# A change to a kernel

A Trainium2 kernel in raw Bass for eight cores. Each change is traced through the code before it is run; then its result is given, and at the end why.

## The inputs

From the reference program:

~~~python
D_MODEL = 2048
BATCH = 16
SEQ = 256
DEPTH = 1
DEC_BATCH = 4
DEC_SEQ = 2048
PAST_LEN = 256
GRID_W = 64
ATT_HEAD_DIM = 64
V_HEAD_DIM = 2 * ATT_HEAD_DIM
ATT_WIDTH = D_MODEL // 2
N_ATT_HEADS = ATT_WIDTH // V_HEAD_DIM
QK_WIDTH = N_ATT_HEADS * 2 * ATT_HEAD_DIM
SGU_WIDTH = D_MODEL // 2
SGU_GROUP_DIM = 128
N_SGU_GROUPS = SGU_WIDTH // SGU_GROUP_DIM
CHUNK = 128
MIX_WIDTH = ATT_WIDTH + SGU_WIDTH
IN_WIDTH = 2 * QK_WIDTH + ATT_WIDTH + 2 * SGU_WIDTH
D_FF = 4 * D_MODEL
Q_BLOCK = 128
ROPE_BASE = 10000.0
EPS = 1e-6
kernel_name = "hybrid_diffattn_sgu_dit_step"
def setup_inputs(seed: int = 0) -> dict:
    key = jax.random.key(seed)
    ks = jax.random.split(key, 24)
    f32 = jnp.float32
    nrm = lambda k, s, sc: jax.random.normal(k, s, f32) * sc
    L, D = DEPTH, D_MODEL
    return {
        "x_prompt": nrm(ks[0], (BATCH, SEQ, D), 1.0),
        "x_sample": nrm(ks[1], (DEC_BATCH, DEC_SEQ, D), 1.0),
        "cache_k": nrm(ks[2], (DEC_BATCH, L, PAST_LEN, N_ATT_HEADS, 2, ATT_HEAD_DIM), 1.0),
        "cache_v": nrm(ks[3], (DEC_BATCH, L, PAST_LEN, N_ATT_HEADS, V_HEAD_DIM), 1.0),
        "c": nrm(ks[4], (DEC_BATCH, D), 1.0),
        "c_ctx": nrm(ks[5], (D,), 1.0),
        "w_ada": nrm(ks[6], (L, D, 6 * D), 0.5 * D ** -0.5),
        "b_ada": nrm(ks[7], (L, 6 * D), 0.02),
        "norm1_w": 1.0 + nrm(ks[8], (L, D), 0.02),
        "norm2_w": 1.0 + nrm(ks[9], (L, D), 0.02),
        "w_in": nrm(ks[10], (L, D, IN_WIDTH), D ** -0.5),
        "q_norm_w": 1.0 + nrm(ks[11], (L, ATT_HEAD_DIM), 0.02),
        "k_norm_w": 1.0 + nrm(ks[12], (L, ATT_HEAD_DIM), 0.02),
        "lambda_q1": nrm(ks[13], (L, ATT_HEAD_DIM), 0.1),
        "lambda_k1": nrm(ks[14], (L, ATT_HEAD_DIM), 0.1),
        "lambda_q2": nrm(ks[15], (L, ATT_HEAD_DIM), 0.1),
        "lambda_k2": nrm(ks[16], (L, ATT_HEAD_DIM), 0.1),
        "subln_w": 1.0 + nrm(ks[17], (L, V_HEAD_DIM), 0.02),
        "sgu_norm_w": 1.0 + nrm(ks[18], (L, SGU_WIDTH), 0.02),
        "w_s": nrm(ks[19], (L, N_SGU_GROUPS, CHUNK, CHUNK), CHUNK ** -0.5),
        "b_s": 1.0 + nrm(ks[20], (L, N_SGU_GROUPS, CHUNK), 0.01),
        "w_o": nrm(ks[21], (L, MIX_WIDTH, D), MIX_WIDTH ** -0.5),
        "w_ff1": nrm(ks[22], (L, D, D_FF), D ** -0.5),
        "w_ff2": nrm(ks[23], (L, D_FF, D), D_FF ** -0.5),
    }
~~~

## The kernel

This version passes the check below. Parts that the changes do not touch are left out, as marked.

~~~python
import heapq
import math
from collections import deque
import numpy as np
import concourse.bass as bass
import concourse.mybir as mybir
from concourse.bass_utils import run_bass_kernel_spmd
F32 = mybir.dt.float32
BF16 = mybir.dt.bfloat16
AF = mybir.ActivationFunctionType
ALU = mybir.AluOpType
AX = mybir.AxisListType
D = 2048
# ... lines 14 to 17 left out
K = 1024
SB = 16512
# ... lines 20 to 26 left out
ADA_SLACK = 2000.0
# ... lines 28 to 46 left out
class Pool:
    def __init__(self, S, items=()):
        self.S = S
        self.free = deque(items)
        self.want = []
        self.held = set()
    def give(self, x):
        for r in self.want:
            if r[0] == "fix" and x in r[2]:
                r[2].discard(x)
                if not r[2]:
                    self.want.remove(r)
                    self.S.wake(r[3], None)
                return
        self.free.append(x)
        self.serve()
    def serve(self):
        while self.free:
            best = None
            for r in self.want:
                if r[0] == "any" and (best is None or r[1] < best[1]):
                    best = r
            if best is None:
                return
            self.want.remove(best)
            self.S.wake(best[3], self.free.popleft())
    def ask(self, th):
        self.S.seq += 1
        self.want.append(("any", (th.prio, self.S.seq), None, th))
        self.serve()
    def ask_fixed(self, th, items):
        missing = set(items)
        for x in items:
            if x in self.free:
                self.free.remove(x)
                missing.discard(x)
        if not missing:
            self.S.wake(th, None)
        else:
            self.want.append(("fix", 0, missing, th))
class Thread:
    __slots__ = ("gen", "prio", "end")
class Sched:
    def __init__(self, nc):
# ... lines 91 to 101 left out
        self.bank = [dict() for _ in range(8)]
# ... lines 103 to 113 left out
        self.mode = None
# ... lines 115 to 119 left out
    def sbuf(self, name, shape, dt, off):
        h = self.nc.alloc_sbuf_tensor_at(name, list(shape), dt, offset=off)
        a = h[:]
        size = 2 if dt == BF16 else 4
        row = int(np.prod(shape[1:]))
        assert off % 32 == 0 and off + row * size <= SBEND, (name, off)
        self.tens[a.tensor.name] = ("s", off, row, size)
        return a
# ... lines 128 to 131 left out
    def banks_of(self, ap):
        size = 2 if ap.dtype == BF16 else 4
        row = 16384 // size
        lo = ap.offset % row
        hi = lo + sum(st * (n - 1) for st, n in ap.ap[1:])
        return range(lo * size // 2048, hi * size // 2048 + 1)
    def grans(self, ap):
        key = (ap.tensor.name, ap.offset, ap.ap)
        g = self.cache.get(key)
        if g is None:
            kind, off, row, size = self.tens[ap.tensor.name]
# ... lines 143 to 153 left out
            lo = (off + offs * size) // 4
            hi = (off + (offs + inner) * size + 3) // 4
# ... lines 156 to 160 left out
    def add(self, eng, fn, reads=(), writes=(), key=None, dr=(), dw=()):
        dma = key is not None
        deps = set()
        sr, sw, banks = [], [], set()
        for a in reads:
            if self.tens[a.tensor.name][0] == "p":
                banks.update(self.banks_of(a))
            else:
                sr.append(self.grans(a))
        for a in writes:
            if self.tens[a.tensor.name][0] == "p":
                banks.update(self.banks_of(a))
            else:
                sw.append(self.grans(a))
        raw = set()
        for g in sr:
            raw.update(np.unique(self.lw[g]).tolist())
        for g in sw:
            raw.update(np.unique(self.lw[g]).tolist())
            for e in ENGS:
                if e != "pe" or eng != "pe" or dma:
                    deps.update(np.unique(self.lr[e][g]).tolist())
        if self.dreads and sw:
            keep = []
            for g, n in self.dreads:
                hit = any(np.intersect1d(g, w, assume_unique=True).size for w in sw if w[0] <= g[-1] and g[0] <= w[-1])
                if hit:
                    deps.add(n)
                else:
                    keep.append((g, n))
            self.dreads = keep
        for b in banks:
            for e, n in self.bank[b].items():
                if e != eng:
                    deps.add(n)
        for k in dr:
            st = self.dram.get(k)
            if st:
                raw.add(st[0])
        for k in dw:
            st = self.dram.get(k)
            if st:
                deps.add(st[0])
                deps.update(st[1])
        if dma and key in self.dlast:
            deps.add(self.dlast[key])
        deps.discard(0)
        raw.discard(0)
        need = []
        for i in deps | raw:
# ... lines 211 to 260 left out
        for g in sw:
# ... lines 262 to 264 left out
        for b in banks:
            self.bank[b][eng] = i
        for k in dr:
            self.dram.setdefault(k, [0, []])[1].append(i)
        for k in dw:
# ... lines 270 to 274 left out
    def post(self, eng, cost, emit, lat, mode=None, nbytes=0, prio=None):
# ... lines 276 to 284 left out
        _, _, ev, cost, emit, lat, mode, nbytes = heapq.heappop(self.q[eng])
# ... lines 286 to 312 left out
    def dma_plan(self):
# ... lines 314 to 318 left out
        left = min(self.rings[k][0][0] / v for k, v in sh.items())
# ... lines 320 to 327 left out
        self.at(max(left, 0.0), tick)
    def wake(self, th, val):
        self.at(0, lambda: self.step(th, val))
    def spawn(self, gen, prio):
        th = Thread()
        th.gen, th.prio, th.end = gen, prio, Ev()
        self.live += 1
        self.wake(th, None)
        return th.end
    def step(self, th, val):
        while True:
# ... lines 339 to 362 left out
            left = [e for e in y if not e.done]
# ... lines 364 to 383 left out
    def mm(self, ops, mode="full", cost=None, prio=None):
# ... lines 385 to 411 left out
    def act(self, out, in_, func, bias=0.0, scale=1.0, accum=None):
        rd = [in_] + [x for x in (bias, scale) if not isinstance(x, float)]
# ... lines 414 to 417 left out
    def acts(self, ops, cost, table=()):
        def emit():
            if table:
                self.nc.scalar.preload_act_table_set(table[0])
            for out, in_, func, bias, scale in ops:
                rd = [in_] + [x for x in (bias, scale) if not isinstance(x, float)]
                self.add("act", lambda e: e.activation(out=out, in_=in_, func=func, bias=bias, scale=scale), reads=rd, writes=[out])
# ... lines 425 to 429 left out
    def tt(self, out, a, b, op, eng="dve"):
        if eng == "any":
            eng = self.pick({"dve": self.cdve((out, a, b), count(a), two=True), "pool": 150 + 2.5 * count(a)})
        cost = self.cdve((out, a, b), count(a), two=True) if eng == "dve" else 150 + 2.5 * count(a)
        return self.post(eng, cost, lambda: self.add(eng, lambda e: e.tensor_tensor(out=out, in0=a, in1=b, op=op),
                                                     reads=[a, b], writes=[out]), LAT[eng])
    def ts(self, out, a, s1, s2, op0, op1=ALU.bypass):
        rd = [a] + [x for x in (s1, s2) if x is not None and not isinstance(x, float)]
        kw = {} if s2 is None else {"op1": op1}
        return self.post("dve", self.cdve((out, a), count(a), scal=len(rd) - 1), lambda: self.add(
            "dve", lambda e: e.tensor_scalar(out=out, in0=a, scalar1=s1, scalar2=s2, op0=op0, **kw), reads=rd, writes=[out]), LAT["dve"])
    def affine(self, out, a, scale, bias):
        n = count(a)
        e = self.pick({"act": self.cact(n, 2 if bias is not None and scale is not None else 1), "dve": self.cdve((out, a), n, scal=2)})
        if scale is None:
            if e == "act":
                return self.act(out, a, AF.Identity, bias=bias)
            return self.ts(out, a, bias, None, ALU.add)
# ... lines 448 to 451 left out
        if bias is None:
            return self.ts(out, a, scale, None, ALU.mult)
        return self.ts(out, a, scale, bias, ALU.mult, ALU.add)
    def stt(self, out, a, s, b, op0, op1, accum=None):
        rd = [a, b] + ([s] if not isinstance(s, float) else [])
        kw = {} if accum is None else {"accum_out": accum}
        return self.post("dve", (140 + count(a)) / 0.96 + (85 if accum is not None else 0), lambda: self.add(
            "dve", lambda e: e.scalar_tensor_tensor(out=out, in0=a, scalar=s, in1=b, op0=op0, op1=op1, **kw),
            reads=rd, writes=[out] + ([accum] if accum is not None else [])), LAT["dve"])
    def copy(self, out, a, eng="any"):
        if eng == "any":
            eng = self.pick({"act": self.cact(count(a)), "dve": self.cdve((out, a), count(a))})
        if eng == "act":
            return self.act(out, a, AF.Copy)
        return self.post("dve", self.cdve((out, a), count(a)), lambda: self.add(
            "dve", lambda e: e.tensor_copy(out=out, in_=a), reads=[a], writes=[out]), LAT["dve"])
    def red(self, out, a):
        return self.post("dve", (140 + count(a)) / 0.96, lambda: self.add(
            "dve", lambda e: e.tensor_reduce(out=out, in_=a, axis=AX.X, op=ALU.add), reads=[a], writes=[out]), LAT["dve"])
    def recip(self, out, a):
        return self.post("dve", 200.0, lambda: self.add("dve", lambda e: e.reciprocal(out=out, in_=a), reads=[a], writes=[out]), LAT["dve"])
    def memset(self, a, v):
        return self.post("dve", (70 + count(a)) / 0.96, lambda: self.add("dve", lambda e: e.memset(a, v), writes=[a]), LAT["dve"])
    def load(self, out, src, key, cast=False, dr=(), prio=None, parts=1):
        if parts > 1:
            n = out.shape[1] // parts
            left = [parts]
            ev = Ev()
            def one():
                left[0] -= 1
                if not left[0]:
                    ev.fire()
            for i in range(parts):
                self.load(out[:, i * n:(i + 1) * n], src[:, i * n:(i + 1) * n], "%s_%d" % (key, i), cast, dr, prio).then(one)
            return ev
        eng = "pool" if cast else "sp"
        nb = 128 * count(src) * 4 if src.ap[0][1] == 128 else 4 * int(np.prod([n for _, n in src.ap]))
        return self.post(eng, 600.0 if cast else 450.0, lambda: self.add(
            eng, lambda e: e.dma_start(out=out, in_=src), writes=[out], key=key, dr=dr), 0, nbytes=nb, prio=prio)
    def store(self, dst, in_, key, dw=(), prio=None, rows=128):
        nb = rows * count(in_) * (2 if in_.dtype == BF16 else 4)
        return self.post("sp", 450.0, lambda: self.add(
            "sp", lambda e: e.dma_start(out=dst, in_=in_), reads=[in_], key=key, dw=dw), 0, nbytes=nb, prio=prio)
    def turn(self, out, in_, key, sbuf_src=True, dr=(), prio=None):
        n = count(out)
        return self.post("sp", 300.0 + 1.7 * n, lambda: self.add(
            "sp", lambda e: e.dma_start_transpose(out=out, in_=in_), reads=[in_] if sbuf_src else [], writes=[out], key=key, dr=dr),
# ... lines 499 to 505 left out
    return int(np.prod([n for _, n in ap.ap[1:]]))
def bview(ap, dims):
    return bass.AP(ap.tensor, ap.offset, [list(ap.ap[0])] + [list(d) for d in dims])
def flat(ap):
    n = len(ap.shape)
    if n == 2:
        return ap
    names = "abcd"[:n - 1]
    return ap.rearrange("p %s -> p (%s)" % (" ".join(names), " ".join(names)))
def build_program():
    nc = bass.Bass("TRN2", target_bir_lowering=False)
    def din(name, shape):
        return nc.dram_tensor(name, list(shape), F32, kind="ExternalInput").ap()
    def dout(name, shape):
        return nc.dram_tensor(name, list(shape), F32, kind="ExternalOutput").ap()
# ... lines 521 to 523 left out
    wa0 = din("wa0", [8, 128, 8192]); wa1 = din("wa1", [32, 128, 4096])
    bcol = din("bcol", [128, 4, 16, 2]); brow = din("brow", [16, 16, 32])
# ... lines 526 to 535 left out
    gsc = nc.dram_tensor("gsc", [2, 2, D], F32).ap()
    gpart = nc.dram_tensor("gpart", [2, 8, 4, 2, 256], F32).ap()
    attd = nc.dram_tensor("attd", [12, 128, 8, 128], BF16).ap()
    x1d = nc.dram_tensor("x1d", [12, 128, D], F32).ap()
    def xrows(tt):
        return xp[tt * 128:(tt + 1) * 128, :] if tt < 4 else xs[(tt - 4) * 128:(tt - 3) * 128, :]
    def yrows(tt):
        return yp[tt * 128:(tt + 1) * 128, :] if tt < 4 else ys[(tt - 4) * 128:(tt - 3) * 128, :]
    S = Sched(nc)
    PS = S.psum("ps")
    PSB = PS.bitcast(BF16)
    banks = Pool(S, range(8))
    def bank(j):
        return PS[:, j * 512:(j + 1) * 512]
    def bank16(j):
        return PSB[:, j * 1024:(j + 1) * 1024]
    o = [0]
    def const(name, shape, dt=F32):
        size = int(np.prod(shape[1:])) * (2 if dt == BF16 else 4)
        a = S.sbuf(name, shape, dt, SB + o[0])
        o[0] += (size + 31) // 32 * 32
        return a
    identb = const("identb", [128, 128], BF16)
    scT = const("scT", [128, 16, 32], BF16)
    A1 = const("A1", [128, 16, 2]); S1 = const("S1", [128, 16, 2])
    A2 = const("A2", [128, 16, 2]); S2 = const("S2", [128, 16, 2])
    nw_t = const("nw_t", [128, 2, 16, 2]); bcol_t = const("bcol_t", [128, 4, 16, 2])
    sel_t = const("sel_t", [128, 2]); subw = const("subw", [128, 128]); sgw = const("sgw", [128, 8])
    qkw_t = const("qkw_t", [128, 4, 64])
# ... lines 565 to 576 stand in the diff
    def hts(kc, tt, n=1):
        if tt < 12:
            return hT[:, kc, tt * 128:(tt + n) * 128]
        return hO[:, kc, (tt - 12) * 128:(tt - 12 + n) * 128]
    wring = [S.sbuf("wr%d" % i, [128, 16, 256], BF16, SB + (94 + 8 * i) * K) for i in range(3)]
    SLOT = 28864
    b0 = SB + 118 * K
    KT, QT, VV = [], [], []
    for i in range(2):
        b = b0 + i * SLOT
        KT.append(S.sbuf("KT%d" % i, [128, 22, 2, 128], BF16, b))
        QT.append(S.sbuf("QT%d" % i, [128, 12, 2, 128], BF16, b + 11264))
        VV.append(S.sbuf("VV%d" % i, [128, 22, 2, 130], BF16, b + 11264 + 6144))
    slot1 = b0 + SLOT
    z1 = b0 + 2 * SLOT
    p1 = z1 + 16 * K
    sqs = Pool(S, [S.sbuf("sq%d" % i, [128, 512], F32, z1 + i * 2048) for i in range(2)])
    t1s = Pool(S, [S.sbuf("t1", [128, 512], F32, z1 + 4096)])
    t2s = Pool(S, [S.sbuf("t2", [128, 512], F32, z1 + 6144)])
    kr = [S.sbuf("kr%d" % i, [128, 512], BF16, z1 + 8192 + i * 1024) for i in range(8)]
    krs = Pool(S, range(8))
    Pt = [S.sbuf("P%d" % i, [128, 2, 1024], BF16, p1 + i * 4096) for i in range(3)]
    Ps = Pool(S)
    modl = S.sbuf("modl", [128, 256], F32, p1 + 12 * K)
    ots = Pool(S, [S.sbuf("ot%d" % i, [128, 256], F32, p1 + (13 + i) * K) for i in range(2)])
    on = [S.sbuf("on%d" % i, [128, 256], BF16, p1 + 15 * K + i * 512) for i in range(4)]
    ons = Pool(S, range(4))
    ada = [S.sbuf("ada%d" % i, [128, 16, 512], BF16, b) for i, b in enumerate((SB + 62 * K, SB + 78 * K, b0))]
    adas = Pool(S, range(3))
    xt = [S.sbuf("xt%d" % i, [128, D], F32, b) for i, b in enumerate((p1, p1 + 8 * K, slot1))]
    xts = Pool(S, range(3))
    xn = [S.sbuf("xn%d" % i, [128, D], BF16, slot1 + (8 + 4 * i) * K) for i in range(5)]
    xns = Pool(S, range(5))
# ... lines 610 to 616 left out
    def evs(n):
        return [Ev() for _ in range(n)]
    def link(op, ev):
        op.then(ev.fire)
        return op
# ... lines 622 to 624 left out
    ada_ev, xev, xnev, raw_ev = [evs(4) for _ in range(8)], evs(20), evs(20), evs(EARLY)
    mod_ev, h_ev = evs(4), evs(4)
# ... lines 627 to 630 left out
    def loads0():
        def ada_load(u):
            j = yield adas
            adabuf[u] = j
            for i in range(4):
                c = slice(i * 2048, (i + 1) * 2048)
                link(S.load(flat(ada[j])[:, c], wa0[u][:, c], "big%d_%d" % (j, i), cast=True), ada_ev[u][i])
        def w_load(i):
            link(S.load(flat(wring[i]), wqkv[i], "wr%d" % i, cast=True, parts=4), W0["qkv"[i]])
        yield from ada_load(0)
        link(S.load(identb, ident, "ident", cast=True), ident_ev)
        yield from ada_load(1)
        w_load(0)
        yield from ada_load(2)
        w_load(1)
        for u in range(3, 8):
            yield from ada_load(u)
# ... lines 648 to 651 left out
    def loads1():
        yield link(S.load(cT_t, cT, "cT"), Ev())
        S.memset(epsc, EPS)
        a = S.memset(scT, 0.0)
        yield S.act(cE_t, cT_t, AF.Exp, scale=-1.0)
        yield S.act(cE_t, cE_t, AF.Ln, bias=1.0)
        yield [a, S.act(cE_t, cE_t, AF.Exp, scale=-1.0)]
        yield link(S.tt(scT[:, :, 0:2], cT_t, cE_t, ALU.mult), sc_ev)
    def x_loads():
        def one(tt):
# ... lines 662 to 664 left out
            link(S.load(xt[j], xrows(tt), "x%s%d" % ("q" if q else "", j), cast=q), xev[tt])
        for tt in range(2):
            yield from one(tt)
        yield [S.load(bcol_t, bcol, "bcol"), S.load(nw_t, nwc, "nwc"), S.load(sel_t, selsum, "sel")]
        const_ev.fire()
        for tt in range(2, EARLY):
            yield from one(tt)
        ops = [S.load(qkw_t, qkw, "qkw"), S.load(lam_t, lamv, "lamv"), S.load(subw, sublnw, "subw"), S.load(sgw, sgunw, "sgw"),
               S.load(tab_c, rcos, "rcos"), S.load(tab_s, rsin, "rsin")]
        S.spawn(tables(ops), 28)
        yield adabuf_ev
        for tt in range(EARLY, 20):
            yield from one(tt)
    def tables(ops):
        yield ops
        done = []
        for (dst, src, n, w) in ((cosq, tab_c, 8, 0), (cosk, tab_c, 16, 2), (sinq, tab_s, 8, 1), (sink, tab_s, 16, 3)):
            done.append(S.tt(dst, src[:, 0:n, :], qkw_t[:, w:w + 1, :].to_broadcast([128, n, 64]), ALU.mult))
        done.append(S.ts(subw, subw, 1.0 - LAM_INIT, None, ALU.mult))
        yield [S.tt(lam_p[:, j, :], lam_t[:, 2 * j, :], lam_t[:, 2 * j + 1, :], ALU.mult) for j in range(2)]
# ... lines 685 to 688 left out
        yield S.ts(neglam, neglam, -LAM_INIT, None, ALU.add)
# ... lines 690 to 692 left out
    def ada_mm(W, b, n, ks=range(16)):
        return S.mm([(b[32 * (kc % 4):32 * (kc % 4) + 32, 0:n], scT[:, kc, :], W[:, kc, :], kc < 4, kc >= 12) for kc in ks],
                    mode="col", cost=0.108 * n * len(ks))
    def ada_cols(mod, b, n, ch, k0, which):
        m = n // 128
        yield S.mm([(b[:, i * 2:i * 2 + 2], mod[:, i * 128:(i + 1) * 128], sel_t, i == 0, i == m - 1) for i in range(m)],
                   mode="f32", cost=110.0 * m)
        src = b[:, 0:2 * m].rearrange("p (k r) -> p k r", r=2)
        bc = bcol_t[:, 2 * which + ch, k0:k0 + m, :]
        A, B = (A1, S1) if which == 0 else (A2, S2)
        if ch == 0:
            yield S.tt(B[:, k0:k0 + m, :], src, bc, ALU.add)
        else:
            yield S.tt(modc[:, 0:m, :], src, bc, ALU.add)
            yield S.stt(A[:, k0:k0 + m, :], modc[:, 0:m, :], 1.0, nw_t[:, which, k0:k0 + m, :], ALU.add, ALU.mult)
    def ada0():
        yield [sc_ev, const_ev]
        for u in range(8):
            j = yield banks
            for i in range(4):
                yield ada_ev[u][i]
                op = ada_mm(ada[adabuf[u]], bank(j), 512, range(4 * i, 4 * i + 4))
# ... lines 715 to 726 left out
        yield S.act(xn[j], xt[b], AF.Square, accum=st[:, 0:1])
# ... lines 728 to 755 left out
    def late_group(t0, n):
        yield xnev[t0:t0 + n] + [mod_ev[3]]
        r = 0 if t0 < 4 else 1
        ends = []
# ... lines 760 to 784 left out
    def chain_qk(b, kind, t0, p, op):
# ... lines 786 to 805 left out
        if t0 < 4:
# ... lines 807 to 815 left out
            if kind == "k":
                kf = yield t2s
                for hf in range(2):
                    ops.append(S.tt(bview(kf[:, hf * 16:hf * 16 + 1], ((64, 8), (32, 2), (1, 16))),
                                    bview(sq[:, hf * 32:hf * 32 + 1], ((64, 8), (16, 2), (1, 16))),
                                    bview(qkw_t[:, wi, hf * 32:hf * 32 + 1], ((0, 8), (16, 2), (1, 16))), ALU.mult))
            yield ops
            sqs.give(sq)
            if kind == "k":
                S.store(sk[t0 * 128:(t0 + 2) * 128, p * 256:(p + 1) * 256].rearrange("(t p) n -> p t n", p=128),
                        kf.rearrange("p (t n) -> p t n", t=2), "sk").then(lambda: t2s.give(kf))
        else:
            sqs.give(sq)
            if not early:
                kj = yield krs
                yield S.tt(g8(kr[kj]), g8(z), rb, ALU.mult)
                banks.give(b)
# ... lines 833 to 839 left out
    def rope(zn, kind, ti, rb=None):
# ... lines 841 to 843 left out
        ops = [S.tt(bview(t1, ((256, 2), (64, 4), (1, 64))), bview(zn, ((256, 2), (64, 4), (1, 64))),
                    bview(ct[:, ti, :], ((64, 2), (0, 4), (1, 64))), ALU.mult)]
        d3 = ((256, 2), (64, 4), (1, 32))
        for hf in range(2):
            ops.append(S.tt(bview(t2[:, hf * 32:hf * 32 + 1], d3), bview(zn[:, 32 - hf * 32:33 - hf * 32], d3),
                            bview(sn[:, ti, hf * 32:hf * 32 + 1], ((64, 2), (0, 4), (1, 32))), ALU.mult))
        yield ops
        if rb is None:
            yield S.tt(zn, t1, t2, ALU.add, eng="any")
        else:
            yield S.tt(t1, t1, t2, ALU.add, eng="any")
            yield S.tt(zn.rearrange("p (g d) -> p g d", d=64), t1.rearrange("p (g d) -> p g d", d=64), rb, ALU.mult)
        t1s.give(t1)
        t2s.give(t2)
    def chain_v(b, t0, p, op):
# ... lines 859 to 863 left out
        if t0 < 4:
            vf = yield t2s
            yield S.copy(vf, bank(b))
            banks.give(b)
            yield S.copy(dst, v4(vf))
        else:
            yield S.copy(dst, v4(bank(b)))
            banks.give(b)
        VVev[p][t0 // 2].fire()
        if t0 < 4:
            S.store(sv_rows, vf.rearrange("p (t n) -> p t n", t=2), "sk").then(lambda: t2s.give(vf))
    def cached(p):
# ... lines 876 to 878 left out
        for t in range(2):
            ops.append(S.load(VV[s][:, 20 + t, :, 0:128], cv[t * 128:(t + 1) * 128, p * 256:(p + 1) * 256].rearrange("p (h d) -> p h d", d=128),
                              "cv%d" % t, cast=True))
        kj = yield krs
        ops.append(S.load(kr[kj].rearrange("p (t n) -> p t n", t=2), ck[:, p * 256:(p + 1) * 256].rearrange("(t p) n -> p t n", p=128),
                          "ck", cast=True))
# ... lines 885 to 892 left out
    def proj_bank(W, kind, t0, p):
        b = yield banks
        for i in range(2):
            for k0 in range(0, 16, 4):
                op = S.mm([(bank(b)[:, i * 256:(i + 1) * 256], hts(kc, t0 + i), W[:, kc, :], kc == 0, kc == 15) for kc in range(k0, k0 + 4)])
        spawn_chain(b, kind, t0, p, op)
        return op
    w_free = Pool(S)
    v0_end = Ev()
    def proj0():
        first = []
        for b in range(4):
            yield [h_ev[b], W0["q"], W0["k"]]
            if b == 0:
                for t0 in range(0, EARLY, 2):
                    for k in range(2):
                        j = yield banks
                        first.append((j, k, t0))
            for j, k, t0 in first:
                op = S.mm([(bank(j)[:, i * 256:(i + 1) * 256], hts(kc, t0 + i), wring[k][:, kc, :], b == 0 and kc == 0 and i == 0, kc == 15)
# ... lines 913 to 917 left out
        for t0 in range(0, EARLY, 2):
            yield from proj_bank(wring[2], "v", t0, 0)
        for t0 in range(EARLY, 20, 2):
            g = max(x for x in group_ev if x <= t0)
            yield group_ev[g]
            for k, kind in enumerate("qkv"):
                if kind == "q" and t0 >= 12:
                    continue
                op = yield from proj_bank(wring[k], kind, t0, 0)
# ... lines 927 to 938 left out
    def w_loads():
        for p, k in blocks:
            j = yield w_free
            wslot[p, k] = j
            link(S.load(flat(wring[j]), wg[k] if p == 4 else wqkv[3 * p + "qkv".index(k)], "wr%d" % j, cast=True, parts=4), wev[p, k])
    def proj(p):
        yield [proj_end[p - 1]]
        chains[p].append(S.spawn(cached(p), 21))
        for k in ORD:
            yield wev[p, k]
            j = wslot[p, k]
            for t0 in range(0, 12 if k == "q" else 20, 2):
                op = yield from proj_bank(wring[j], k, t0, p)
            op.then(lambda j=j: w_free.give(j))
        op.then(proj_end[p].fire)
    ada_end, ada_mm_end = Ev(), Ev()
    def ada1():
# ... lines 956 to 995 stand in the diff
    def finalize(h, q0, op):
        yield op
        st = yield stats
        ot = yield ots
        v = lambda m, i: O[m][:, i * 130:i * 130 + 128]
        c = lambda i: slice(i * 128, (i + 1) * 128)
        yield S.recip(st[:, 0:4].rearrange("p (m t) -> p m t", m=2), bview(PS[:, 4 * 512 + 128:4 * 512 + 129], ((512, 2), (130, 2))))
        a = S.tt(ot.rearrange("p (t d) -> p t d", d=128), bview(O[0], ((130, 2), (1, 128))), bview(st[:, 0:1], ((1, 2), (0, 128))), ALU.mult)
        yield [a, S.ts(st[:, 2:4], st[:, 2:4], neglam[:, 0:1], None, ALU.mult)]
        yield [S.stt(ot[:, c(i)], v(1, i), st[:, 2 + i:3 + i], ot[:, c(i)], ALU.mult, ALU.add) for i in range(2)]
        Otok.give(0)
        j = yield ons
        yield [S.stt(on[j][:, c(i)], ot[:, c(i)], 1.0, ot[:, c(i)], ALU.mult, ALU.mult, accum=st[:, 4 + i:5 + i]) for i in range(2)]
        yield rsqrt(st[:, 6:8], st[:, 4:6], 1.0 / 128)
        yield [S.stt(on[j][:, c(i)], ot[:, c(i)], st[:, 6 + i:7 + i], subw, ALU.mult, ALU.mult) for i in range(2)]
# ... lines 1011 to 1013 left out
        yield S.store(attd[t0:t0 + 2, :, h, :].rearrange("t p n -> p t n"), on[j].rearrange("p (t d) -> p t d", d=128), "on%d" % j,
                      dw=[("att", t0 + i, h) for i in range(2)])
        ons.give(j)
        att_ev[q0 // 256][h].fire()
    def attention(p):
        s = p % 2
        yield [sc_end[p - 1], QTev[p][0], tab_ev]
        if p == 0:
# ... lines 1022 to 1024 left out
            yield (banks, range(6))
# ... lines 1026 to 1064 left out
        for i0 in range(0, len(items), 4):
            its = items[i0:i0 + 4]
# ... lines 1067 to 1078 left out
            left = [2]
            def one():
                left[0] -= 1
                if left[0] == 0:
# ... lines 1083 to 1089 left out
        if p == 3:
            yield Stok
            for j in range(4):
                banks.give(j)
# ... lines 1094 to 1096 left out
        if p == 3:
            for j in (4, 5):
                banks.give(j)
        att_end[p].fire()
    rawa = S.sbuf("rawa", [128, 4, 1024], F32, SB + 126 * K)
    rawb = S.sbuf("rawb", [128, 8, 1024], F32, SB + 62 * K)
    raw = [rawa[:, i, :] for i in range(4)] + [rawb[:, i, :] for i in range(8)]
    gn = S.sbuf("gn", [128, 12, 1024], BF16, z1 - 24 * K)
    sguT = S.sbuf("sguT", [128, 8, NTOK], BF16, SB + 126 * K)
    wu_t = [S.sbuf("wu%d" % i, [128, 16, 128], BF16, z1 + i * 4 * K) for i in range(3)]
    wus = Pool(S, range(3))
    bs_t = S.sbuf("bs_t", [128, 8, 128], F32, z1 + 12 * K)
    wsb = S.sbuf("wsb", [128, 1024], BF16, p1)
# ... lines 1110 to 1115 stand in the diff
    wu_ev, gn_ev, wo_ev = evs(8), evs(3), evs(4)
    g_end, gelu_ev, u_end, mix_end, bs_ev, ln_ev = Ev(), Ev(), Ev(), Ev(), Ev(), Ev()
    g1_ev, g2_ev = Ev(), Ev()
    def gate_load(i, g):
        return S.load(g, bass.AP(gsc.tensor, i * 2 * D, [[0, 128], [D, 2], [1, D]]), "g%d" % i, cast=True,
                      dr=[("gsc", i, u, r) for u in range(8) for r in range(2)])
    def gates():
        yield [proj_end[3], att_end[2]]
        def out(j, t0, nb, op):
            yield op
            r = rawa[:, t0:t0 + 2, :] if t0 < 4 else rawb[:, t0 - 4:t0 - 2, :]
            yield S.copy(r[:, :, nb * 256:(nb + 1) * 256], bank(j).rearrange("p (t n) -> p t n", t=2))
            banks.give(j)
            rawd[t0][nb].fire()
            rawd[t0 + 1][nb].fire()
        ends = []
        for nb in range(4):
            yield wev[4, nb]
            w = wslot[4, nb]
            for t0 in range(0, 12, 2):
                j = yield banks
                for i in range(2):
                    for k0 in range(0, 16, 4):
                        op = S.mm([(bank(j)[:, i * 256:(i + 1) * 256], hts(kc, t0 + i), wring[w][:, kc, :], kc == 0, kc == 15) for kc in range(k0, k0 + 4)])
                ends.append(S.spawn(out(j, t0, nb, op), 24))
            op.then(lambda w=w: w_free.give(w))
        yield op
        link(S.load(flat(wo_t[0]), wo[0], "big0", cast=True, parts=8), wo_ev[0])
        yield ada_mm_end
        link(S.load(flat(wo_t[1]), wo[1], "big1", cast=True, parts=8), wo_ev[1])
        yield ends
        g_end.fire()
    def small_loads():
# ... lines 1149 to 1152 left out
        ops = [S.load(flat(bs_t), bsb, "bsb")]
        def first_gate():
            yield ada_end
            link(gate_load(0, g1_t), g1_ev)
        S.spawn(first_gate(), 17)
        yield [att_end[3]]
        yield ops + [S.load(wsb, wsT, "wsb", cast=True)]
# ... lines 1160 to 1164 left out
    def wu_go(gi, j):
        wubuf[gi] = j
        link(S.load(flat(wu_t[j]), wu[gi], "wu%d" % j, cast=True, parts=2), wu_ev[gi])
# ... lines 1168 to 1175 left out
    def g_norm():
# ... lines 1177 to 1179 left out
        for tb in range(3):
            sts = []
            def part(tt, st):
# ... lines 1183 to 1186 left out
                else:
                    yield S.stt(gn[:, tt, :], raw[tt], 1.0, raw[tt], ALU.mult, ALU.mult, accum=st[:, 2:3])
                yield S.ts(st[:, 3:4], st[:, 0:1], 1.0 / 1024, None, ALU.mult)
                yield S.tt(st[:, 4:5], st[:, 3:4], st[:, 3:4], ALU.mult)
                yield S.stt(st[:, 5:6], st[:, 2:3], 1.0 / 1024, st[:, 4:5], ALU.mult, ALU.subtract)
            ends = []
            for tt in range(tb * 4, tb * 4 + 4):
                st = yield stats
                sts.append(st)
                ends.append(S.spawn(part(tt, st), 15 + tb))
            yield ends
# ... lines 1198 to 1201 left out
            def tail(tt, st):
                yield S.ts(gn[:, tt, :], raw[tt], st[:, 3:4], st[:, 6:7], ALU.subtract, ALU.mult)
# ... lines 1204 to 1206 left out
            if tb:
                link(S.load(flat(wo_t[tb + 1]), wo[tb + 1], "big%d" % (tb + 1), cast=True, parts=8), wo_ev[tb + 1])
    def units():
        yield [g_end]
        mixes = []
        def u_unit(j, gi, tb, op):
            gu = sguT[:, gi, tb * 512:(tb + 1) * 512]
            yield [op, gelu_ev] + ([gn_ev[0]] if gi < 6 else [])
            e = S.act(gu, bank(j), AF.Gelu_apprx_tanh)
            yield e
            banks.give(j)
            yield [gn_ev[tb], bs_ev]
            j = yield banks
            yield S.mm([(bank(j)[:, i * 128:(i + 1) * 128], gn[:, tb * 4 + i, gi * 128:(gi + 1) * 128], wsb[:, gi * 128:(gi + 1) * 128],
                         i == 0, i == 3) for i in range(4)])
            tm = yield tms
            q4 = lambda a: a.rearrange("p (t n) -> p t n", t=4)
            yield S.stt(q4(tm), q4(bank(j)), sgw[:, gi:gi + 1], bview(bs_t[:, gi, :], ((0, 4), (1, 128))), ALU.mult, ALU.add)
            banks.give(j)
            yield S.tt(gu, tm, gu, ALU.mult)
            tms.give(tm)
        for gi in UORD:
            yield wu_ev[gi]
            for tb in range(3):
                j = yield banks
                for k0 in range(0, 16, 4):
                    op = S.mm([(bank(j), wu_t[wubuf[gi]][:, kc, :], hts(kc, tb * 4, 4), kc == 0, kc == 15) for kc in range(k0, k0 + 4)])
# ... lines 1234 to 1239 left out
    xw = [S.sbuf("xw%d" % i, [128, D], F32, z1 - (24 - 8 * i) * K) for i in range(3)]
    xws = Pool(S, range(3))
    att_t = [S.sbuf("at0", [128, 8, 128], BF16, p1 + 14 * K), hT[:, 0:8, 11 * 128:], hT[:, 8:16, 11 * 128:]]
    atts = Pool(S, range(1))
    xm = [S.sbuf("xm%d" % i, [128, D], BF16, z1 + i * 4 * K) for i in range(2)]
    xms = Pool(S, range(2))
    at_ev, xw_ev, x1_ev, h2_ev, h2raw = evs(12), evs(12), evs(12), evs(3), evs(12)
    atbuf, xwbuf = {}, {}
    wo_end = Ev()
    def wo_loads():
        yield gn_ev
        for tt in range(12):
# ... lines 1252 to 1254 left out
            link(S.turn(att_t[j], attd[tt].rearrange("p h d -> p (h d)"), "at%d" % j, sbuf_src=False, dr=[("att", tt, h) for h in range(8)]), at_ev[tt])
    def xw_loads():
        yield mix_end
        for tt in range(12):
            j = yield xws
            xwbuf[tt] = j
            link(S.load(xw[j], xrows(tt), "xw%d" % j), xw_ev[tt])
    def wo_thread():
        yield u_end
        def out(j, tt, nb, op):
# ... lines 1265 to 1267 left out
            tw = yield tms
            yield S.tt(tw, bank(j), g1_t[:, r, c], ALU.mult)
            banks.give(j)
            yield xw_ev[tt]
            b = xwbuf[tt]
            yield S.tt(xw[b][:, c], xw[b][:, c], tw, ALU.add)
            tms.give(tw)
        for tt in range(12):
            yield at_ev[tt]
            js = []
            for nb in range(4):
                yield wo_ev[nb]
                j = yield banks
                js.append(j)
                for k0 in range(0, 8, 4):
                    op = S.mm([(bank(j), att_t[atbuf[tt]][:, kc, :], wo_t[nb][:, kc, :], kc == 0, False) for kc in range(k0, k0 + 4)])
# ... lines 1284 to 1286 left out
            ends = []
            for nb in range(4):
                j = js[nb]
                for k0 in range(8, 16, 4):
                    op = S.mm([(bank(j), sguT[:, kc - 8, tt * 128:(tt + 1) * 128], wo_t[nb][:, kc, :], False, kc == 15) for kc in range(k0, k0 + 4)])
                ends.append(S.spawn(out(j, tt, nb, op), 20))
            norms.append(S.spawn(norm2(tt, ends), 18))
        op.then(wo_end.fire)
    norms = []
    def norm2(tt, ends):
        yield ends
# ... lines 1298 to 1302 left out
        sto = link(S.store(x1d[tt], xw[b], "x1d%d" % b, dw=[("x1", tt)]), x1_ev[tt])
        yield S.act(xm[j], xw[b], AF.Square, accum=st[:, 0:1])
# ... lines 1305 to 1310 left out
        h2raw[tt].fire()
    def mod2(tb):
        yield h2raw[tb * 4:tb * 4 + 4] + [ada_end]
        r = 0 if tb == 0 else 1
        yield [S.affine(hts(kc, tb * 4, 4), hts(kc, tb * 4, 4), A2[:, kc, r:r + 1], S2[:, kc, r:r + 1]) for kc in range(16)]
        h2_ev[tb].fire()
    def ln_again():
        yield mix_end
        yield S.table(LN_SET)
        ln_ev.fire()
    f0 = z1 + 8 * K
    wf_t = [S.sbuf("wf%d" % i, [128, 4096], BF16, f0 + 8 * K * i) for i in range(2)]
    wfs = Pool(S, range(2))
    acc = S.sbuf("acc", [128, 12, D], F32, SB + 62 * K)
    wf_t += [S.sbuf("wf%d" % (2 + i), [128, 4096], BF16, SB + (142 + 8 * i) * K) for i in range(2)]
    aT = S.sbuf("aT", [128, 8, NTOK], BF16, SB + 158 * K)
    order = []
    for rd in range(8):
# ... lines 1329 to 1356 stand in the diff
            yield op
            rl = yield tms
            yield S.act(rl, bank(j), AF.Relu)
            banks.give(j)
            yield S.tt(aT[:, fc, tb * 512:(tb + 1) * 512], rl, rl, ALU.mult)
            tms.give(rl)
# ... lines 1363 to 1377 stand in the diff
                seq += [(j, f, tb) for j in (2, 3) for f in range(2) for tb in range(3)]
            else:
                seq = [(j, f, tb) for j in range(4) for f in range(2) for tb in range(3)]
            last = {u[0]: i for i, u in enumerate(seq)}
            a_ev = {}
            for i, (j, f, tb) in enumerate(seq):
                k = ("1", rd, j)
                yield [wf_ev[k]] + ([h2_ev[tb]] if rd == 0 else [])
                W = wf_t[wfbuf[k]].rearrange("p (k n) -> p k n", k=16)
                b = yield banks
                for k0 in range(0, 16, 8):
                    op = S.mm([(bank(b), W[:, kc, f * 128:(f + 1) * 128], h2T[:, kc, tb * 512:(tb + 1) * 512], kc == 0, kc == 15)
                               for kc in range(k0, k0 + 8)])
                a_ev[j * 2 + f, tb] = S.spawn(out1(b, j * 2 + f, tb, op), 20)
                if last[j] == i:
                    op.then(lent[k].fire if k in lent else lambda k=k: wfs.give(wfbuf[k]))
            for nb in range(4):
                k = ("2", rd, nb)
                yield wf_ev[k]
                W = wf_t[wfbuf[k]].rearrange("p (k n) -> p k n", k=8)
                for tt in range(12):
                    if nb == 0 and tt % 4 == 0:
                        yield [a_ev[fc, tt // 4] for fc in range(8)]
                    b = yield banks
                    op = S.mm([(bank(b), aT[:, fc, tt * 128:(tt + 1) * 128], W[:, fc, :], fc == 0, fc == 7) for fc in range(8)])
                    S.spawn(out2(b, rd, nb, tt, op), 20)
# ... lines 1404 to 1411 left out
    for tt in range(20):
        S.spawn(norm_x(tt), 20)
    for tt in range(EARLY):
# ... lines 1415 to 1421 left out
    for p in range(1, 4):
        S.spawn(proj(p), 30)
    for p in range(4):
        S.spawn(attention(p), 10)
    S.spawn(gates(), 32)
    S.spawn(small_loads(), 17)
    S.spawn(g_norm(), 15)
    S.spawn(units(), 34)
    S.spawn(wo_loads(), 17)
    S.spawn(xw_loads(), 17)
    S.spawn(wo_thread(), 36)
    S.spawn(ln_again(), 17)
# ... lines 1434 to 1440 stand in the diff
    return nc
PM = np.arange(64).reshape(2, 2, 16).transpose(1, 0, 2).reshape(64)
PR = np.arange(64).reshape(2, 32)[::-1].reshape(64)
def _rope(order):
    freqs = (10000.0 ** (-np.arange(16, dtype=np.float32) / 16)).astype(np.float32)
    ar = (order // 64).astype(np.float32)[:, None] * freqs
    ac = (order % 64).astype(np.float32)[:, None] * freqs
    ang = np.concatenate([ar, ar, ac, ac], axis=-1)
    cos = np.cos(ang).astype(np.float32)
    sin = np.sin(ang).astype(np.float32)
    sgn = np.concatenate([-np.ones(16), np.ones(16), -np.ones(16), np.ones(16)]).astype(np.float32)
    lay = lambda a: np.ascontiguousarray(a[:, PM].reshape(16, 128, 64).transpose(1, 0, 2))
# ... lines 1453 to 1457 left out
def kernel(x_prompt, x_sample, cache_k, cache_v, c, c_ctx, w_ada, b_ada, norm1_w, norm2_w, w_in,
# ... lines 1459 to 1470 left out
    wa1 = np.concatenate([_pack(wa[:, ch * D:(ch + 1) * D], 256) for ch in (3, 4, 2, 5)])
# ... lines 1472 to 1478 left out
    shared = {
        "wa0": np.ascontiguousarray(wa0), "wa1": wa1,
        "bcol": np.ascontiguousarray(np.stack([colr(ba[j]) for j in (0, 1, 3, 4)], axis=1)),
        "brow": np.ascontiguousarray(np.stack([np.stack([ba[j].reshape(8, 8, 32)] * 2, axis=1) for j in (2, 5)]).reshape(16, 16, 32).transpose(1, 0, 2)),
# ... lines 1483 to 1499 left out
        order = np.concatenate([own, oth])
# ... lines 1501 to 1527 left out
~~~

## The check

Each version is built for the chip and then run in the instruction-level simulator with its race detector on. The run must end, and the outputs must be finite and agree with the reference within bounds. A version can fail by a data race, a semaphore race, a deadlock, NaN or inf, wrong values, a read of memory that it has not written, or a refusal by the build. The simulator fills memory that was never written with NaN and refuses most reads of bytes that still belong to an earlier tile.

## Change 1, to the kernel above

~~~diff
--- before.py
+++ after.py
@@ -565,12 +565,12 @@
     neglam = const("neglam", [128, 1]); epsc = const("epsc", [128, 1])
     gp = const("gp", [16, 4, 32])
     gsts = Pool(S, [const("gst%d" % i, [16, 32]) for i in range(2)])
+    brs = [const("br%d" % i, [16, 32]) for i in range(2)]
     stats = Pool(S, [const("st%d" % i, [128, 8]) for i in range(24)])
     modc = const("modc", [128, 4, 2])
     assert o[0] <= 6 * K, o[0]
     cosq = S.sbuf("cosq", [128, 8, 64], BF16, SB + 6 * K); sinq = S.sbuf("sinq", [128, 8, 64], BF16, SB + 7 * K)
     cosk = S.sbuf("cosk", [128, 16, 64], BF16, SB + 8 * K); sink = S.sbuf("sink", [128, 16, 64], BF16, SB + 10 * K)
-    brw = S.sbuf("brw", [16, 16, 32], F32, SB + 12 * K)
     hT = S.sbuf("hT", [128, 16, NTOK], BF16, SB + 14 * K)
     h2T = hT
     hO = S.sbuf("hO", [128, 16, 1024], BF16, SB + 62 * K)
@@ -956,40 +956,47 @@
         def row_sums(c, u, stores):
             yield stores
             yield gtok
-            yield S.load(gp, bass.AP(gpart.tensor, (c * 8 + u) * 2048, [[32, 16], [512, 4], [1, 32]]), "gp", dr=[("gp", c, u, r) for r in range(2)])
+            b = brs[u % 2]
+            yield [S.load(b, brow[:, c * 8 + u, :], "br%d" % (u % 2)), S.load(gp, bass.AP(gpart.tensor, (c * 8 + u) * 2048, [[32, 16], [512, 4], [1, 32]]), "gp", dr=[("gp", c, u, r) for r in range(2)])]
             gst = yield gsts
             yield S.red(gst, bview(gp, ((1, 32), (32, 4))))
             gtok.give(0)
-            yield S.tt(gst, gst, brw[:, c * 8 + u, :], ALU.add)
+            yield S.tt(gst, gst, b, ALU.add)
             yield [S.store(gsc[c, r, u * 256:(u + 1) * 256].rearrange("(b n) -> b n", n=32), gst[r * 8:r * 8 + 8, :], "gst%d" % r,
                            dw=[("gsc", c, u, r)], rows=8) for r in range(2)]
             gsts.give(gst)
         gtok = Pool(S, [0])
         ends = []
+        def tiles(i0, i1, w, name, m):
+            nxt = S.load(flat(w), wa1[i0], name, cast=True, parts=4)
+            for i in range(i0, i1):
+                chunk, u = divmod(i, 8)
+                ld = nxt
+                yield ld
+                yield ADA_SLACK
+                j = yield banks
+                yield ada_mm(w, bank(j), 256)
+                if i < i1 - 1:
+                    nxt = S.load(flat(w), wa1[i + 1], name, cast=True, parts=4)
+                yield S.copy(m, bank(j)[:, 0:256])
+                if chunk < 2:
+                    yield from ada_cols(m, bank(j), 256, chunk, u * 2, 1)
+                    banks.give(j)
+                else:
+                    banks.give(j)
+                    stores = [S.store(gpart[chunk - 2, u, :, r, :], m[r::32, :], "gp%d" % r, dw=[("gp", chunk - 2, u, r)], rows=4) for r in range(2)]
+                    ends.append(S.spawn(row_sums(chunk - 2, u, stores), 16))
+                    yield stores
         yield v0_end
-        nxt = S.load(flat(wring[2]), wa1[0], "wr2", cast=True, parts=4)
-        ends.append(S.load(brw, brow, "brw"))
-        for i in range(32):
-            chunk, u = divmod(i, 8)
-            ld = nxt
-            yield ld
-            yield ADA_SLACK
-            j = yield banks
-            yield ada_mm(wring[2], bank(j), 256)
-            if i < 31:
-                nxt = S.load(flat(wring[2]), wa1[i + 1], "wr2", cast=True, parts=4)
-            yield S.copy(modl, bank(j)[:, 0:256])
-            if chunk < 2:
-                yield from ada_cols(modl, bank(j), 256, chunk, u * 2, 1)
-                banks.give(j)
-            else:
-                banks.give(j)
-                stores = [S.store(gpart[chunk - 2, u, :, r, :], modl[r::32, :], "gp%d" % r, dw=[("gp", chunk - 2, u, r)], rows=4) for r in range(2)]
-                ends.append(S.spawn(row_sums(chunk - 2, u, stores), 16))
-                yield stores
+        yield from tiles(0, 24, wring[2], "wr2", modl)
         ada_mm_end.fire()
         yield ends
         ada_end.fire()
+        yield wo_end
+        yield h2raw
+        yield from tiles(24, 32, g2w, "g2w", modf)
+        yield ends
+        link(gate_load(1, g2_t), g2_ev)
     att_ev = [evs(8) for _ in range(6)]
     Stok, Otok = Pool(S, [0]), Pool(S, [0])
     O = [bank(4), bank(5)]
@@ -1110,6 +1117,9 @@
     tms = Pool(S, [S.sbuf("tm%d" % i, [128, 512], F32, p1 + 8 * K + i * 2048) for i in range(3)])
     g1_t = S.sbuf("g1_t", [128, 2, D], BF16, SB + 6 * K)
     g2_t = S.sbuf("g2_t", [128, 2, D], BF16, SB + 6 * K)
+    g2w = S.sbuf("g2w", [128, 16, 256], BF16, SB + 6 * K)
+    modf = S.sbuf("modf", [128, 256], F32, p1 + 14 * K)
+    x1b = S.sbuf("x1b", [128, 512], F32, p1 + 15 * K)
     wo_t = [S.sbuf("wo%d" % i, [128, 16, 512], BF16, SB + (62 + 16 * ((i + 2) % 4)) * K) for i in range(4)]
     UORD = (6, 7, 0, 1, 2, 3, 4, 5)
     rawd = [evs(4) for _ in range(12)]
@@ -1329,28 +1339,20 @@
         order += [("1", rd, j) for j in range(4)] + [("2", rd, j) for j in range(4)]
     wf_ev = {k: Ev() for k in order}
     wfbuf = {}
-    acc_ev = evs(12)
+    x1t = Pool(S, [0])
+    FOLD = 3
     lent = {}
     def wf_loads():
         yield mix_end
         for k in order:
             if k[1] == 0 and k[0] == "1" and k[2] >= 2:
-                yield wo_end
+                yield [wo_end] + h2raw
                 j = k[2]
                 lent[k] = Ev()
             else:
                 j = yield wfs
             wfbuf[k] = j
             link(S.load(wf_t[j], (wf1 if k[0] == "1" else wf2)[k[1] * 4 + k[2]], "wf%d" % j, cast=True), wf_ev[k])
-    def acc_loads():
-        yield [wo_end]
-        yield norms
-        link(gate_load(1, g2_t), g2_ev)
-        for tt in range(12):
-            if tt >= 10:
-                yield lent["1", 0, tt - 8]
-            yield x1_ev[tt]
-            link(S.load(acc[:, tt, :], x1d[tt], "acc%d" % tt, dr=[("x1", tt)]), acc_ev[tt])
     def ff():
         yield wo_end
         def out1(j, fc, tb, op):
@@ -1363,15 +1365,29 @@
         def out2(j, rd, nb, tt, op):
             r = 0 if tt < 4 else 1
             c = slice(nb * 512, (nb + 1) * 512)
-            yield [op, g2_ev]
-            tf = yield tms
-            yield S.tt(tf, bank(j), g2_t[:, r, c], ALU.mult)
-            banks.give(j)
-            yield acc_ev[tt]
-            yield S.tt(acc[:, tt, c], acc[:, tt, c], tf, ALU.add)
-            tms.give(tf)
-            if rd == 7:
-                S.store(yrows(tt)[:, c], acc[:, tt, c], "acc%d" % tt)
+            fold = FOLD + tt % 4
+            yield op
+            if rd == 0:
+                yield S.copy(acc[:, tt, c], bank(j))
+                banks.give(j)
+            elif rd <= fold:
+                yield S.tt(acc[:, tt, c], acc[:, tt, c], bank(j), ALU.add)
+                banks.give(j)
+                if rd == fold:
+                    yield [g2_ev, x1_ev[tt]]
+                    yield x1t
+                    ld = S.load(x1b, x1d[tt, :, c], "x1b", dr=[("x1", tt)])
+                    yield [ld, S.tt(acc[:, tt, c], acc[:, tt, c], g2_t[:, r, c], ALU.mult)]
+                    yield S.tt(acc[:, tt, c], acc[:, tt, c], x1b, ALU.add)
+                    x1t.give(0)
+            else:
+                tf = yield tms
+                yield S.tt(tf, bank(j), g2_t[:, r, c], ALU.mult)
+                banks.give(j)
+                yield S.tt(acc[:, tt, c], acc[:, tt, c], tf, ALU.add)
+                tms.give(tf)
+                if rd == 7:
+                    S.store(yrows(tt)[:, c], acc[:, tt, c], "acc%d" % tt)
         for rd in range(8):
             if rd == 0:
                 seq = [(j, f, tb) for j in (0, 1) for f in range(2) for tb in (0, 1)] + [(j, f, 2) for j in (0, 1) for f in range(2)]
@@ -1434,7 +1450,6 @@
     for tb in range(3):
         S.spawn(mod2(tb), 17)
     S.spawn(wf_loads(), 17)
-    S.spawn(acc_loads(), 17)
     S.spawn(ff(), 38)
     S.run()
     S.wait_all_stores([k for k in S.dlast if k[:3] == "acc" or k[:2] == "sk"])
~~~

### Trace

1. Hunks, in order.
- Constants: `brs` adds two [16,32] fp32 tiles; `brw` at SB+12K is removed.
- `ada1`: `row_sums` loads `brs[u % 2]` per call, keys `br0`/`br1`. The loop becomes `tiles`; 0..23 run as before, 24..31 run after `wo_end` and `h2raw` in `g2w`/`modf`, then `gate_load(1, g2_t)`.
- New tensors: `g2w` at SB+6K (8 KiB), `modf` at p1+14K (1 KiB), `x1b` at p1+15K (2 KiB).
- `wf_loads`: lent buffers also wait for `h2raw`; `acc_loads` and `acc_ev` go; `x1t` and `FOLD = 3` arrive.
- `out2`: copy at rd 0, ungated sum up to `fold`, gate and residual at `fold`, gated sums after.
- The `acc_loads` spawn is removed.

2. Space. `brs` adds 2 × 128 = 256 B of constants; the total against 6K is not formed here. The end of `x1b` is p1 + 17408 = SB + 212352. `on[3]` ends at p1 + 15K + 2048, the same byte, so `SBEND` already admits it. 16512 + 212352 = 228864 is under the 229376 of a 224 KiB partition. `wf_t[1]` spans z1+16K..z1+24K = p1..p1+8K, `tms` p1+8K..p1+14K, then `modf`, then `x1b`: no overlap among the four.

3. Chunk meaning. `wa1` is packed `(3, 4, 2, 5)`: tiles 0..15 give S2/A2, 16..23 gate 0, 24..31 gate 1. `ada_end` after tiles 0..23 therefore still covers `mod2` and `first_gate`, whose `dr` names `("gsc", 0, u, r)`. Gate 1 is loaded after `yield ends`, which then holds sixteen events, so all gate 1 stores are emitted first.

4. Can two `row_sums` clash on `brs[u % 2]`? Thread u releases `gtok` after `S.red`, then posts `S.tt(gst, gst, b)` in the same step. Thread u+2 writes that buffer only after thread u+1 has taken the token, waited for its loads and a reduce. It also needs two more tiles, each with a weight load and `ADA_SLACK`. The add of thread u is long emitted by then, and `deps.update(... self.lr[e][g])` orders the new load after that read. `brow[:, c*8+u, :]` is [16,32] with index at most 15, matching `b`.

5. `g2w` shares bytes with `g1_t` and `g2_t`. `g1_t` is last read in `out` of `wo_thread`; `norm2(tt)` begins with `yield ends` and finishes with `h2raw[tt].fire()`, so `yield h2raw` puts every such read before the first `g2w` load. The last `ada_mm` on `g2w` (i = 31) is yielded before `gate_load`, and the `pe` read record is included because `dma` is true. `g2_t` is read only after `g2_ev` at `fold`. For rd > fold the read has no `g2_ev` wait of its own; step 8 takes that up.

6. `modf` covers `at0` and `ots[1]`, and `x1b` covers `at0` and `on`. `at0` is read by the wo matmuls, all emitted before `wo_end`; `on` is finished by then, since its stores feed those turns. `m[r::32, :]` has the form of the old `modl` store and is followed by `yield stores` before the next copy into `m`. `scT` sits among the constants and is written in `loads1`. The matmuls with `kc < 4` start all four quadrants afresh, so a reused bank does no harm.

7. Waits that leave with `acc_loads`: `wo_end`, `norms`, `lent`, `x1_ev`. `acc` spans SB+62K..SB+158K, 8 KiB per tile.
- `wo_t` (62K..126K) and `sguT` (126K..150K) are read by matmuls emitted before `wo_end`, which `ff` waits for.
- `xw` starts at z1−24K = SB + 153984 B (150.4K) and runs to z1, so it overlaps `acc[11]`, `wf_t[3]` and `aT`. The rd 0 copy to tile 11 follows `a_ev[fc, 2]` for fc up to 7, which needs `wf_ev["1",0,3]`, now behind `h2raw`. The x1d store is posted before `h2raw` fires, and `dreads` orders later writers after it once emitted.
- `wf_t[2]`, `wf_t[3]` equal `acc[10]`, `acc[11]`. All stage "1" matmuls of rd 0 that read them precede the stage "2" matmul in the same thread and priority, and `out2` waits on that op. The copy therefore comes after them, with the `pe` read record as dependency. These buffers are never given to `wfs`, because `lent[k].fire` replaces the give.

The rd 0 `S.copy` writes each (tt, nb) block of `acc` before rd 1 reads it.

8. Arithmetic for tt = 0, fold 3: acc = p0, then +p1, +p2, +p3, then × g2, + x1, then + g2·p4 … g2·p7. The sum is x1 + g2·Σp, the same as before, in fp32. For tt = 3, fold 6: one gated round remains, rd 7, which stores. Fold is at most 6, so rd 7 always takes the `else` branch with the store.

Can round fold+1 add into `acc[:, tt, c]` before the fold thread has multiplied by the gate? No event links the two, so model time decides.
- `g2_ev`: eight tiles, each a 2 MiB fp32 cast load, 2 µs of slack, a matmul and a copy, cost about 10 to 20 µs each with shared DMA, so 80 to 160 µs plus the last `row_sums` and the gate load.
- One ff round has 24 × 16 + 48 × 8 = 768 matmuls of 512 columns, about 165 µs. The first fold falls in the second half of rd 3, near 580 µs, and its successor a round later. The gate is ready well before.
- `x1t`: at most three tiles × four blocks = 12 folds per round, each a 256 KiB load and two vector ops, a few µs. They clear well inside 165 µs.

The order holds with wide margin, which also covers the unguarded `g2_t` read of step 5.

9. Deadlock? The fold thread returns its bank before it waits on `g2_ev`, so `tiles` can still obtain one. `x1t` is held across a load and two ops that need no pool. For tiles 24..31 `tiles` holds one bank through a matmul and a copy only. `h2raw` does not depend on `ada1`'s second half, and `wf_loads` waits on events that `norm2` fires without ff. No cycle forms.

10. Operands. `S.tt(acc, acc, bank(j))` has one PSUM input, which the Trainium skill's page "PSUM — Partial Sum Buffer" allows for VectorE. The other adds and the multiply have SBUF inputs starting at partition 0. `x1d[tt, :, c]` is [128,512] fp32, loaded on `sp` without cast, after `x1_ev[tt]` and with `dr=[("x1", tt)]`. The semaphore keys change from thirteen loads' worth (`brw`, `acc0..11`, the latter kept by the stores) to seven new ones; the allocation lines are left out. The final wait still finds `acc` keys through the stores.

11. Weighing. No fault follows from the printed lines. The riskiest access is the rd 0 copy into `acc[10]` and `acc[11]`, closed by `yield op` and by `yield [wo_end] + h2raw`. The fold order rests on timing with a large margin, and the constant and semaphore totals stay unformed. The version is expected to pass.

Verdict before the run: it passes the check (chance of passing: 77 in 100).

### Result

The version failed with a data race.

~~~text
RaceCondition: Single-core race (core 0)
WRITE(wf3_173) without proper synchronization with prior op READ(xw0_163) that updates d_x1d0 to 64, but this WRITE only waited on d_x1d0 >= 48. Both are SDMA packets (numbered per (queue, engine) ring, over the whole run, in the order their producers registered them): prior is packets on HWDGE queue of SP (qSPDynamicHW) engines 0,1,2,3,4,5,6,7,8,9,10,11,12,13,14,15 (#239 on engine 0); current is packets on SWDGE queue 0 (qPoolDynamic) engines 0,1,2,3,4,5,6,7,8,9,10,11,12,13,14,15 (#276 on engine 0): different DMA queues, and nothing but a waited semaphore orders packets across queues. Remedy: [cut]
Prior Instruction I-13480 :  SP DMACopy wait:S[c_dve]>=1249 out=[dt.float32@x1d_set+2359296:[[2048, 128], [1, 2048]]] in=[dt.float32@xw0_163_set:[[2048, 128], [1, 2048]]] queue=qSPDynamicHW mode=Copy oob_is_err=True cce_op=AluOpType.bypass single_packet=False ant_dge_precooked=True  update:S[d_x1d0]+=16
Current Instruction I-13767 :  PL DMACopy out=[dt.bfloat16@wf3_173_set:[[4096, 128], [1, 4096]]] in=[dt.float32@wf1_set+1572864:[[4096, 128], [1, 4096]]] queue=qPoolDynamic mode=Copy oob_is_err=True cce_op=AluOpType.bypass single_packet=False ant_dge_precooked=False  update:S[d_wf3]+=16
~~~

## Trying a fix

wf1 offset 1572864 is 3 x 524288, so the write is key ("1", 0, 3). x1d offset 2359296 is tile 9, whose store from xw[0] is the fourth on its key: it makes 64, while the write knew only 48. xw[0] covers SB+153984 to SB+162176; wf_t[3] ends, and aT begins, at SB+161792. The added h2raw wait lets ff write aT[:, 0, 0:512] first. That write meets the last 384 bytes of the store's read, and `add` then discards the whole entry from `self.dreads`. The later wf3 load overlaps the discarded remainder and finds nothing. An entry must lose only granules actually overwritten, whose later writers are ordered through `self.lw`. Mending `add` covers every partially overlapped DMA read, in either order of the two writers.

~~~diff
--- before.py
+++ after.py
@@ -184,9 +184,12 @@
             keep = []
             for g, n in self.dreads:
-                hit = any(np.intersect1d(g, w, assume_unique=True).size for w in sw if w[0] <= g[-1] and g[0] <= w[-1])
-                if hit:
+                rest = g
+                for w in sw:
+                    if w[0] <= g[-1] and g[0] <= w[-1]:
+                        rest = np.setdiff1d(rest, w, assume_unique=True)
+                if rest.size < g.size:
                     deps.add(n)
-                else:
-                    keep.append((g, n))
+                if rest.size:
+                    keep.append((rest, n))
             self.dreads = keep
         for b in banks:
~~~

After the aT write, the store's entry still holds the bytes below SB+161792, so the wf3 load takes the dependency and waits for 64. Extra dependencies name only operations already emitted and should close no cycle. No space or semaphore is added. The list grows longer, and left-out code could limit waits. A second fault may have been hidden, most likely in the fold order that rests on model time; that keeps the odds below certainty. Chance of passing: 80 in 100.

The patched version passed the check.

The pass confirms that the load lacked the wait and that keeping the rest of the record supplies it; this cures the fault. The patched version was not run on a chip. Nothing of the change is given up. That aT was written first was inferred from `ff`, since the message does not name that writer. Taking `h2raw` back out of `wf_loads` is another place, but would leave the dropped record in `add`.

## Why change 1 failed

The deciding rule is in `add`: a partial overlap used up the record of the whole DMA read. In the passing kernel `yield wo_end` alone posted the load earlier, likely while the record stood.

A chip is exposed too (not run). The Trainium skill's page "DMA: Bandwidth & Descriptors" states that only the completion semaphore orders DMAs, so weights could reach `x1d[9]`.

The trace in hindsight. Step 7 went wrong. It found that `xw` "overlaps `acc[11]`, `wf_t[3]` and `aT`", then closed with "`dreads` orders later writers after it once emitted". It took the record to serve every later writer. With three tensors over `xw[0]`, the question was which writes first. The rd 0 `seq` opens with `j in (0, 1)` and `tb in (0, 1)`, which need neither `wf_t[3]` nor all of `h2raw`, so the `aT` write can precede the delayed load.

Step 11 leaned on `yield [wo_end] + h2raw` as a closing line. That yield only sets when the load is posted, while the dependencies on earlier operations are collected in `add`. "No fault follows from the printed lines" was false, since the loop that drops the record is printed. The riskiest access it named was the copy into `acc`, while the racing write is the load into `wf_t[3]`. The patched version passed with the fold order of step 8 as it stood, so no second fault showed there.

To carry over. When a change moves a write into bytes that a store DMA reads, read how the dependency tracker retires that read record, and list every tensor overlapping the source in emission order. If the first partial overlap drops the record, the second writer gets no wait from it.
